# A change to a kernel

A Trainium2 kernel in raw Bass. Each change is traced through the code before it is run; then its result is given, and at the end why.

## The inputs

From the reference program:

~~~python
D_MODEL = 1024
BATCH = 1
SEQ = 512
DEPTH = 1
CHUNK = 64
N_META = 16
N_HEADS = 8
HEAD_DIM = 64
V_HEAD_DIM = 2 * HEAD_DIM
ATT_QK = N_HEADS * 2 * HEAD_DIM
ATT_V = N_HEADS * V_HEAD_DIM
CONV_CH = D_MODEL
CONV_K = 31
D_FF = 2816
FFN_CONV_K = 3
QB = 128
NEG_INF = -1e30
IN_COLS = 2 * ATT_QK + ATT_V + 2 * CONV_CH + 2 * D_MODEL
DEPTH_2 = 2
EXPAND = 2
D_MIX = EXPAND * D_MODEL
D_CONV = D_MIX // 2
D_RET = D_MIX - D_CONV
CONV_GROUPS = 8
CONV_K_2 = 3
RET_HEADS = 8
RET_HEAD_DIM = D_RET // RET_HEADS
CHUNK_2 = 128
ROPE_BASE = 10000.0
NORM_EPS = 1e-6
IN_COLS_2 = 4 * D_CONV + 4 * D_RET
_drawn_inputs = setup_inputs
def setup_inputs(seed=0):
    out = dict(first_inputs(seed))
    for name, value in second_inputs(seed + 1).items():
        if name != "x":
            out[name + "_2"] = value
    return out
def setup_inputs(seed=0):
    import zlib
    import numpy as np
    out = dict(_drawn_inputs(seed))
    spreads = {}
    factors = {'conv_ln_b': 3.718}
    for name, (base, spread) in spreads.items():
        noise = np.random.default_rng([zlib.crc32(name.encode()), seed]).standard_normal(out[name].shape)
        drawn = base * np.exp(spread * noise) if base else spread * noise
        out[name] = __import__('jax').numpy.asarray(drawn.astype(out[name].dtype))
    for name, factor in factors.items():
        out[name] = (out[name] * factor).astype(out[name].dtype)
    return out
~~~

## The kernel

This version passes the check below. Parts that the changes do not touch are left out, as marked.

~~~python
import concourse.bass as bass
from concourse import mybir
from contextlib import ExitStack
class Count:
    def __init__(self, sem):
        self.sem, self.n = sem, 0
    def up(self, by):
        self.n += by
        return (self, self.n)
def flat(tokens):
    for t in tokens:
        if isinstance(t, list):
# ... lines 13 to 18 left out
    def put(self, after, emit, mark=True):
# ... lines 20 to 28 left out
        for after, emit, sem, by in self.ops:
# ... lines 30 to 41 left out
):
    F = mybir.dt.float32
    R = mybir.dt.float32r
# ... lines 45 to 48 left out
    D = 1024
# ... lines 50 to 58 left out
    EPS = 1e-6
# ... lines 60 to 62 left out
    with ctx:
# ... lines 64 to 86 left out
        WHI = [at(f"whi{i}", [128, 1024], R, o_whi + 4096 * i) for i in range(3)]
        WLO = [at(f"wlo{i}", [128, 1024], R, o_wlo + 4096 * i) for i in range(3)]
# ... lines 89 to 115 left out
        nst = const("nst", [128, 16])
        na = const("na", [128, 16])
        nx = const("nx", [128, 16])
        rcol = const("rcol", [128, 16])
        ast = const("ast", [128, 8, 8])
        ss = const("ss", [128, 16])
# ... lines 122 to 129 left out
        M = at("m", [128, KT, TQ], F, o_u)
        MLO = at("mlo", [128, KT, TQ], R, o_u)
        K = at("k", [128, NH, T1], F, o_k)
        MHI = at("mhi", [128, KT, T1], R, o_k)
# ... lines 134 to 155 left out
        ps_h = ctx.enter_context(nc.psum_tensor("ps", [128, 4096], F))
        P = ps_h[:, :]
# ... lines 158 to 160 left out
        def mm(after, o, w, m, start, stop_, mark=False):
            return pe.put(after, lambda e: e.matmul(o, w, m, start=start, stop=stop_), mark)
        def mm_on(after, o, w, m, start, stop_, mark=False):
            return pe.put(after, lambda e: e.matmul(o, w, m, start=start, stop=stop_, skip_group_check=True), mark)
        def tr(after, o, i, mark=False):
# ... lines 166 to 168 left out
        def act(after, o, i, func, **kw):
            return ac.put(after, lambda e: e.activation(o, i, func, **kw))
        def tt(after, o, a, b, op):
            return dv.put(after, lambda e: e.tensor_tensor(o, a, b, op))
        def ts(after, o, a, s1, op0, s2=None, op1=None):
            if op1 is None:
                return dv.put(after, lambda e: e.tensor_scalar(o, a, s1, None, op0))
            return dv.put(after, lambda e: e.tensor_scalar(o, a, s1, s2, op0, op1))
# ... lines 177 to 250 left out
        def part(w, c0, at_):
            unit(cols(w, c0), BY_K if len(at_) == 2 else SEVEN)
            place.extend(at_)
# ... lines 254 to 282 left out
        before = [max((r for r in range(s) if place[r] == place[s]), default=None) for s in range(len(slots))]
# ... lines 284 to 327 left out
        def split_hi(s):
# ... lines 329 to 336 left out
            hi = WHI[place[s]][:, 0:n].rearrange("p (k c) -> p k c", k=k1 - k0)
            lo = WLO[place[s]][:, 0:n].rearrange("p (k c) -> p k c", k=k1 - k0)
# ... lines 339 to 342 left out
        def split_lo(s):
            u, box, last = slots[s]
            hi, lo, raw, t_hi = halves[s]
# ... lines 346 to 390 left out
        def products(slot, ks, xh, xl, xtok, dst, after, first, last, base=0):
            hi, lo, t_w = slot
            token = None
            for n, k in enumerate(ks):
                for c, parts in enumerate(dst):
                    wh, wl = hi[:, base + n, 128 * c:128 * c + 128], lo[:, base + n, 128 * c:128 * c + 128]
                    for i, (w, m) in enumerate(((wh, xh), (wh, xl), (wl, xh))):
                        for j, (o, a, b) in enumerate(parts):
                            begins = first and n == 0 and i == 0
                            ends = last and n == len(ks) - 1 and i == 2
# ... lines 401 to 408 left out
                            t = mm(wait, o, w, m[:, k, a:b], begins, ends, mark=end)
# ... lines 410 to 422 left out
        def tile(n, xh, xl, xtok, x0=0, midway=None):
            p = next_pair()
            z, dst = tile_dst(p, n, x0)
            slot = take()
# ... lines 427 to 455 left out
        def whole():
# ... lines 457 to 490 left out
            t_e = act([t_s], nx[:, 8:9], ss[:, 4:5], ACT.Sqrt)
# ... lines 492 to 496 left out
            def square_x(t):
                src = XT[:, t - 1, :] if t else XM[0:NM, :]
                n = 128 if t else NM
                t_sq[t] = act([t_x[t], t_sq.get(t - 2, t_e)], JUNK[t % 2][0:n, :], src, ACT.Square, accum_out=ss[0:n, t:t + 1])
# ... lines 501 to 516 left out
            def scale_tokens(part):
                ts_ = PARTS_X[part][1]
                c = slice(ts_[0], ts_[-1] + 1)
                t = ts([[t_sq[t] for t in ts_]], nx[:, c], ss[:, c], 1.0 / D, ALU.mult, EPS, ALU.add)
                t_r = rsqrt_act([t], rcol[:, c], nx[:, c], na[:, c])
                return [ts([t_r, t_id], DG[0:128 if t else NM, t, 0:128 if t else NM], ident[0:128 if t else NM, 0:128 if t else NM],
                           rcol[0:128 if t else NM, t:t + 1], ALU.mult) for t in ts_]
            def spread_tokens(part, d, bank):
                x, ts_ = PARTS_X[part]
                c = 512 * bank
                for t, tok in zip(ts_, d):
                    n = 128 if t else NM
                    tb = mm([tok, t_ones, claim(bank)], P[:, c:c + n], ones[0:n, :], DG[0:n, t, 0:n], True, True, mark=True)
# ... lines 530 to 548 left out
            def start():
# ... lines 550 to 600 left out
                act([t_e], nx[:, 9:10], nx[:, 8:9], ACT.Sigmoid)
# ... lines 602 to 643 left out
            def conv_tap(f, j, t_u):
                src = U[:, f, 14 + j:14 + j + TQ]
                w = cv[:, f, j:j + 1]
                if j == 0:
                    t_conv[f] = ts([t_u, t_vec], C[:, f, :], src, w, ALU.mult, cv[:, f, CB:CB + 1], ALU.add)
# ... lines 649 to 667 left out
            for j in range(4):
# ... lines 669 to 677 left out
                for c, (z, t, banks) in enumerate(zs):
# ... lines 679 to 726 left out
            for h in range(NH):
                z, t, banks = tile(TQ, NHI, NLO, xtok, Q0)
                t_q[h] = act([t], Q[:, h, :], z, ACT.Copy, scale=0.125)
# ... lines 730 to 733 left out
            for i in range(2):
                t = tt([t_lm], LAM[:, 2 * i, :], LAM[:, 2 * i, :], LAM[:, 2 * i + 1, :], ALU.mult)
                t_l = dv.put([t], lambda e, i=i: e.tensor_reduce(na[:, i:i + 1], LAM[:, 2 * i, :], AX.X, ALU.add))
            t_e = act([t_l], nx[:, 0:2], na[:, 0:2], ACT.Exp)
            t = tt([t_e], neglam, nx[:, 1:2], nx[:, 0:1], ALU.subtract)
            t_lam = ts([t], neglam, neglam, -LAM_INIT, ALU.add)
            t_ws = ts([t_vec], wsub, cf[:, 176:177], 1.0 - LAM_INIT, ALU.mult)
            s = {}
            z3 = P[:, 3072 + 256:3072 + 770]
            def ln_mean():
                mm([t_sum[0], claim(6)], z3[:, 0:256], ones_d, LNS[:, 0:256], True, True)
                s["mean"] = mm([claim(7)], z3[:, 256:TQ], ones_d, LNS[:, 256:TQ], True, True, mark=True)
            def ln_centre(fs):
                for f in fs:
                    if f < KT:
                        t_conv[f] = tt([s["mean"], t_conv[f]], C[:, f, :], C[:, f, :], z3, ALU.subtract)
                        s["q", f] = act([t_conv[f], s.get(("sq", f - 2))], SQ[f % 2], C[:, f, :], ACT.Square)
                    g = f - 1
                    if g == 0:
                        s["sq", 0] = s["s"] = dv.put([s["q", 0]], lambda e: e.tensor_copy(LNS, SQ[0]))
                    elif g > 0:
                        s["sq", g] = s["s"] = tt([s["q", g], s["s"]], LNS, LNS, SQ[g % 2], ALU.add)
# ... lines 756 to 758 left out
            def ln_var():
                for t, n in enumerate(SIZES):
                    tk = mm([s["s"]] + claim(6), P[0:n, 3072 + t:3073 + t], LNS[:, 128 * t:128 * t + n], ones[:, 0:1], True, True, mark=True)
                tz = vset([], nx[:, 0:5], 1.0)
                a = ts([tk, tz], nx[:, 0:4], P[:, 3072:3076], 1.0 / D, ALU.mult, LN_EPS, ALU.add)
                b = ts([tk, tz], nx[0:2, 4:5], P[0:2, 3076:3077], 1.0 / D, ALU.mult, LN_EPS, ALU.add)
                release([a, b], 6)
                s["v"] = tk
                s["r"] = rsqrt([a, b], rcol[:, 0:5], nx[:, 0:5], na[:, 0:5])
            def ln_bc():
                toks = []
                for t, n in enumerate(SIZES):
                    dg = SQ[t // 4][0:n, 128 * (t % 4):128 * (t % 4) + n]
                    d = ts([s["r"]], dg, ident[0:n, 0:n], rcol[0:n, t:t + 1], ALU.mult)
                    toks.append(mm([d, claim(6, 7)], z3[:, 128 * t:128 * t + n], ones[0:n, :], dg, True, True, mark=True))
                s["rb"] = act([toks], LNR, z3, ACT.Copy)
                release(s["rb"], 6, 7)
            def ln_out(fs):
                for f in fs:
                    t = stt([s["rb"], t_conv[f]], C[:, f, :], C[:, f, :], cv[:, f, CLNW:CLNW + 1], LNR, ALU.mult, ALU.mult)
                    t_conv[f] = act([t], C[:, f, :], C[:, f, :], ACT.Silu, bias=cv[:, f, CLNB:CLNB + 1])
# ... lines 780 to 791 left out
            def mini_scores():
                for h in range(NH):
                    t = mm([mini["b"], t_k] + claim(6), P[0:NM, MB + 4 * h:MB + 4 * h + 4], K[:, h, 0:NM], BDQ[:, h, :], True, True, mark=h == 7)
                mini["s"] = act([t], STS, P[0:NM, MB:MB + 32], ACT.Copy)
            def mini_max():
                t = tr([mini["s"]], P[0:32, MB + 64:MB + 80], STS, mark=True)
                sc = P[0:32, MB + 64:MB + 80]
                t = dv.put([t], lambda e: e.tensor_reduce(nx[0:32, 0:1], sc, AX.X, ALU.max, negate=True))
                mini["e"] = act([t], PW, sc, ACT.Exp, bias=nx[0:32, 0:1], accum_out=na[0:32, 0:1])
            def mini_soft():
                t = recip([mini["e"]], rcol[0:32, 0:1], na[0:32, 0:1])
                u = stt([t_lam, t_cst], nx[0:32, 1:2], cst[0:32, 3:4], neglam[0:32, :], cst[0:32, 2:3], ALU.mult, ALU.add)
                t = tt([t, u], na[0:32, 1:2], rcol[0:32, 0:1], nx[0:32, 1:2], ALU.mult)
                mini["p"] = ts([t], PW, PW, na[0:32, 1:2], ALU.mult)
            def mini_turn():
                t = mm([mini["p"]], P[0:NM, MB + 96:MB + 112], PW, cst[0:32, 4:20], True, True, mark=True)
                mini["a"] = act([t], AM, P[0:NM, MB + 96:MB + 112], ACT.Copy)
            def mini_values():
                for h in range(NH):
                    t = mm([mini["a"], t_v], P[:, MB + 128 + 2 * h:MB + 130 + 2 * h], V[0:NM, 0, 128 * h:128 * h + 128],
# ... lines 812 to 815 left out
            def mini_mean():
                mini["n"] = mm([mini["q"], t_ones], P[:, MB + 160:MB + 176], ones, SQM, True, True, mark=True)
            def mini_norm():
                v, o = ones_d[:, 0:16], ones_d[:, 16:32]
                t = ts([mini["n"]], v, P[:, MB + 160:MB + 176], 1.0 / 128, ALU.mult, EPS, ALU.add)
# ... lines 821 to 832 left out
            for i, (kind, f) in enumerate([("a", f) for f in range(4)] + [("c", f) for f in range(8)] + [("a", f) for f in range(4, 8)]):
                z, t, banks = tile(TQ, NHI, NLO, xtok, Q0, midway.get(i))
# ... lines 835 to 843 left out
                if i in first:
                    first[i]()
            assert not loose
            t_n_used = t
            t_rows = [po.put([t_n_used], lambda e, i=i: e.memset(AT[i][:, 4, :], 0.0)) for i in range(2)]
            t_c = [None] * KT
            def ln_split(fs):
                for f in fs:
                    if f < KT:
                        t_c[f] = [act([t_conv[f], t_n_used], NHI[:, f, 0:TQ], C[:, f, :], ACT.Copy)]
                    g = f - 1
                    if g >= 0:
                        t_c[g].append(tt([t_c[g][0]], CLO[:, g, :], C[:, g, :], NHI[:, g, 0:TQ].bitcast(F), ALU.subtract))
            ln_split(range(4))
            PN = P[:, 0:2048].rearrange("p (g m c) -> p g m c", g=2, m=2)
            PW2 = P[:, 0:2048].rearrange("p (m c) -> p m c", m=2)
            spare = [0]
            def spare_bank():
                spare[0] += t_mini[0] is not None
                return 5 + spare[0] % (2 if quarters else 3)
            t_exp, t_a, t_tr, t_at, t_pv, t_o, t_ft, t_y = {}, {}, {}, {}, {}, {}, {}, {}
# ... lines 865 to 871 stand in the diff
            def where(i):
                return (PN[:, i % 2], 0, [(i % 2 * 2,), (i % 2 * 2 + 1,)]) if ORDER[i % 4] < 3 else (PW2, 496, [(0, 1), (2, 3)])
            def scores(i):
                h, t, nk = head(i)
                sv, c0, banks = where(i)
                col = ast[:, i % 8, :]
                cut = [(0, nk)] if t < 3 else [(0, NM), (NM, nk)]
                toks = []
                for a, b in cut:
                    for m in range(2):
                        r = slice(64 * m, 64 * m + 64)
                        toks.append(mm([t_q[h], t_k[h], claim(*banks[m])], sv[:, m, c0 + a:c0 + b],
                                       Q[r, h, 2 + 128 * t:130 + 128 * t], K[r, h, a:b], True, True, mark=True))
                t_s[i] = toks
            def highest(i):
                h, t, nk = head(i)
                sv, c0, banks = where(i)
                t = vset([t_s[i]], sv[0:64, :, c0 + nk - 64:c0 + nk], -1e30)
                breath()
                t_max[i] = dv.put([t_s[i], t], lambda e: e.tensor_reduce(ast[:, i % 8, 0:2], sv[:, :, c0:c0 + nk], AX.X, ALU.max, negate=True))
            def soften(i):
# ... lines 893 to 897 left out
                for m, buf, used in ((0, P0[i % 3], t_tr.get(i - 3)), (1, P1[i % 2], t_a.get(i - 2))):
                    te = act([tx, used], buf[:, 0:nk], sv[:, m, c0:c0 + nk], ACT.Exp, bias=col[:, m:m + 1], accum_out=col[:, 2 + m:3 + m])
# ... lines 900 to 909 left out
            def turn(i):
# ... lines 911 to 921 left out
                x1 = act([tk, t_pv.get(i - 2)], at_[:, 0:t + 1, :], P[:, 2048:2176 + 128 * t].rearrange("p (j c) -> p j c", c=128), ACT.Copy)
# ... lines 923 to 925 left out
            def values(i):
                h, t, nk = head(i)
                at_, vc = AT[i % 2], slice(128 * h, 128 * h + 128)
                b = spare_bank()
                o = P[:, 512 * b:512 * b + 128]
                mm([t_at[i], t_v[h], claim(b)], o, at_[:, 4, :], V[:, 0, vc], True, False)
                for j in range(t + 1):
                    tk = mm([], o, at_[:, j, :], V[:, 1 + j, vc], False, j == t, mark=j == t)
                t_pv[i] = tk
                rr = ast[:, i % 8, 4:5]
                x1 = act([tk, t_a[i], t_ft.get((h - 2, t))], OS[4 * (h % 2) + t], o, ACT.Copy, scale=rr)
                x2 = act([x1], o, o, ACT.Square, scale=rr, accum_out=ss[:, 4 * (h % 4) + t:4 * (h % 4) + t + 1])
                release(x2, b)
                t_o[h, t] = [x1, x2]
            def head_norm(h):
                c = slice(4 * (h % 4), 4 * (h % 4) + 4)
                t = ts([[t_o[h, j] for j in range(4)]], nx[:, c], ss[:, c], 1.0 / 128, ALU.mult, EPS, ALU.add)
                yield
                t = yield from rsqrt_steps([t], rcol[:, c], nx[:, c], na[:, c])
                t_r2[h] = t
            def head_scale(h):
                for j in range(4):
                    o = OS[4 * (h % 2) + j]
                    t_y[h, j] = act([t_r2[h]], o, o, ACT.Copy, scale=rcol[:, 4 * (h % 4) + j:4 * (h % 4) + j + 1])
# ... lines 950 to 960 left out
            def head_sum(h):
                t_g[h] = a = tt([t_g[h], t_mini[0], t_m[h]], M[:, h, :], M[:, h, :], GA[:, h, :], ALU.add)
                mtok[h] = [act([a, t_sc[h]], MHI[:, h, 0:TQ], M[:, h, :], ACT.Copy)]
            def head_split(h):
                mtok[h].append(tt(mtok[h], MLO[:, h, :], M[:, h, :], MHI[:, h, 0:TQ].bitcast(F), ALU.subtract))
            part = {}
            t_sc = {}
            def conv_out_quarter(h, q):
                if q == 0:
                    part["slot"] = take(0)
                a, n = ((0, 256), (256, 258))[q // 2]
                z = P[:, 3584:3584 + n]
                (t,) = products(part["slot"], range(4 * (q % 2), 4 * (q % 2) + 4), NHI, CLO, t_c, [[(z, a, a + n)]],
# ... lines 974 to 980 left out
            def first_conv(ks):
                if ks[0] == 0:
                    part["slot"] = take(0)
                cuts = ((0, 256, 7), (256, 258, 5))
                for k in ks:
                    for a, n, b in cuts:
                        (part[b],) = products(part["slot"], [k], NHI, CLO, t_c, [[(P[:, 512 * b:512 * b + n], a, a + n)]],
# ... lines 988 to 995 left out
            vset([], nst[:, 0:1], 1.0)
            quarters = [(f, q) for f in range(1, KT) for q in range(4)]
            def attention_step(i):
# ... lines 999 to 1030 left out
                for _ in range(EARLY[i] if i < len(EARLY) else QUARTERS[r] if i < 31 else len(quarters)):
# ... lines 1032 to 1051 left out
            def lead_out(*ks):
                for k in ks:
                    if k % 4 == 0:
                        lead["slot"] = take(0)
                    lead["t"] = list(products(lead["slot"], [k], MHI, MLO, mtok, [d for _, d, _ in lead["zd"]],
# ... lines 1057 to 1060 left out
            def last_head(h):
# ... lines 1062 to 1065 left out
                xs = [slice(2, 256), slice(256, TQ)]
                g = [stt([t_ft[h, 3], t_ws, t_ga[h]], GA[:, h, x], o[:, x.start - 2:x.stop - 2], wsub, GA[:, h, x], ALU.mult, ALU.mult) for x in xs]
                release(g, b)
                xs = [slice(0, 256), slice(256, TQ)]
                a = [tt([t, t_mini[0], t_m[h]], M[:, h, x], M[:, h, x], GA[:, h, x], ALU.add) for t, x in zip(g, xs)]
                hi = [act([t, t_sc[h]], MHI[:, h, x], M[:, h, x], ACT.Copy) for t, x in zip(a, xs)]
                lo = [tt([t], MLO[:, h, x], M[:, h, x], MHI[:, h, x].bitcast(F), ALU.subtract) for t, x in zip(hi, xs)]
                last_tok.extend([[t, u] for t, u in zip(hi, lo)])
# ... lines 1074 to 1079 left out
            t_e = act([t_exp[31]], nst[:, 1:2], nst[:, 0:1], ACT.Sqrt)
# ... lines 1081 to 1088 left out
            c = slice(12, 16)
            v = ts([[t_o[7, j] for j in range(4)]], nx[:, c], ss[:, c], 1.0 / 128, ALU.mult, EPS, ALU.add)
            q = act([v, t_e], na[:, c], nx[:, c], ACT.Sqrt)
# ... lines 1092 to 1094 left out
            t_r2[7] = newton([q, v], rcol[:, c], nx[:, c], na[:, c])
# ... lines 1096 to 1103 left out
            for n, ((z0, d0, b0), (z1, d1, b1)) in enumerate([lead["zd"]] * 2):
                lead["t", n] = list(products(lead["slot"], [7], MHI, MLO, [None] * 7 + [last_tok[n]], [d0[n:n + 1], d1[n:n + 1]], [None] * 2, False, True, base=3))
            lead["t"] = [[lead["t", n][c] for n in range(2)] for c in range(2)]
            mtok[7] = last_tok
# ... lines 1108 to 1116 left out
            def add_square(f, src, after):
                n = src.shape[1]
                a = act([after, sq_used[f % 2]], SQF[f % 2][:, 0:n], src, ACT.Square)
# ... lines 1120 to 1124 left out
            for j in range(4):
                if j == 0:
                    zs = [(z, lead["t"][c], banks) for c, (z, _, banks) in enumerate(lead["zd"])]
                else:
                    zs = two_tiles(([pair_dst(TQ), pair_dst(TQ)], HALVES), MHI, MLO, mtok)
                for c, (z, t, banks) in enumerate(zs):
# ... lines 1131 to 1134 left out
                    b = act([a, t_vec], NHI[:, f, 0:TQ], H[:, f, Q0:T1], ACT.Copy, scale=w)
# ... lines 1136 to 1149 left out
            def ffn_stats():
                for t, n in enumerate(SIZES):
                    tk = mm([t_sum2[0]], P[0:n, t:t + 1], SUM[:, 128 * t:128 * t + n], ones[:, 0:1], True, True, mark=True)
                tz = vset([], nx[:, 0:5], 1.0)
                a = ts([tk, tz], nx[:, 0:4], P[:, 0:4], 1.0 / D, ALU.mult, EPS, ALU.add)
                b = ts([a], nx[0:2, 4:5], P[0:2, 4:5], 1.0 / D, ALU.mult, EPS, ALU.add)
                t = rsqrt([a, b], rcol[:, 0:5], nx[:, 0:5], na[:, 0:5])
                st["d"] = [ts([t], DGF[0:n, i, 0:n], ident[0:n, 0:n], rcol[0:n, i:i + 1], ALU.mult) for i, n in enumerate(SIZES)]
            def ffn_broadcast():
                places = [P[:, 0:128], P[:, 128:256], P[:, 1024:1152], P[:, 1152:1280], P[:, 770:772]]
                for i, n in enumerate(SIZES):
                    tk = mm([st["d"][i]], places[i], ones[0:n, :], DGF[0:n, i, 0:n], True, True, mark=True)
# ... lines 1162 to 1167 left out
            def up_out(z, t, banks, j, atok, jl):
# ... lines 1169 to 1173 left out
                b = act([a, t_vec, y_used[n]], y, zr[:, 0:T2], ACT.Identity, bias=cf[:, 132 + j:133 + j], scale=cf[:, j:j + 1])
# ... lines 1175 to 1204 left out
            def chain(o, i, s1, op0, s2=None, op1=None):
                loose.append(lambda: tb.update(t=ts([tb["t"], t_cst], o, i, s1, op0, s2, op1)))
            def tables():
# ... lines 1208 to 1215 left out
                def sines():
                    t_tab.append(act([tb["t"]], SIN, TB[0], ACT.Sin, scale=cst[:, 1:2]))
                    tb["t"] = act([tb["t"]], TB[2], TB[0], ACT.Sin, scale=0.5)
# ... lines 1219 to 1221 left out
                loose.append(lambda: t_tab.append(ts([tb["t"]], COS, TB[2], 1.0, ALU.add)))
# ... lines 1223 to 1227 left out
            def last_sum(f, after):
                a = act([after, sq_used[f % 2]], SQF[f % 2][:, 0:T2], H[:, f, NM:T1], ACT.Square)
                if f == 0:
                    t_sum2[0] = dv.put([a], lambda e: e.tensor_copy(SUM[:, 0:T2], SQF[0][:, 0:T2]))
                    s_two[0] = sq_used[0] = ts([a], SUM2[:, 0:T2], SQF[0][:, 0:T2], wf2[:, 0:1], ALU.mult)
# ... lines 1233 to 1241 left out
            def down_parts(f):
                hx, w = H[:, f, NM:T1], wfp[:, f:f + 1]
                b = act([t_hsum[f], t_w], NHI[:, f, 0:T2], hx, ACT.Copy, scale=w)
# ... lines 1245 to 1283 left out
            MXH = at("mxh", [128, 16, T2], R, o_c)
# ... lines 1285 to 1288 left out
            MXL = at("mxl", [128, 16, T2], R, o_c + 32768)
# ... lines 1290 to 1298 left out
            OSC, VSC = [at(n, [128, 4, NH], F, o_t + 768 + 128 * i) for i, n in enumerate(("osc", "vsc"))]
# ... lines 1300 to 1311 left out
            XA = [temp(f"xa{i}", [128, T2]) for i in range(2)]
# ... lines 1313 to 1317 left out
            OUT = at("outs", [128, 4, D], F, o_nlo)
            PBC = at("pbc", [128, D], F, o_nhi)
            c_pbc = Count(sem("pbc"))
# ... lines 1321 to 1338 left out
            def layer(l):
# ... lines 1340 to 1422 left out
                def seven(dst, banks, after, hook):
                    s0 = taken[0]
                    taken[0] += 4
                    def slot(i):
# ... lines 1427 to 1475 left out
                mtok = [None] * 16
# ... lines 1477 to 1486 left out
                for p in range(4):
# ... lines 1488 to 1543 left out
                    fin = {}
                    for name, bb in (("v", bv), ("z", bz)):
                        for half in HALVES if name == "v" or p == 0 else []:
                            fill(taken[0] + 1)
                            hi, lo, t_w2 = ready[taken[0]]
# ... lines 1549 to 1582 left out
                    def scores(c):
                        z1, z2 = 512 * r0, 512 * r1
                        for n in range(4):
                            x = slice(128 * n, 128 * n + 128)
                            t = mm([t_rot["k", c], t_rot["q", c], claim(r0)], P[:, z1 + 128 * n:z1 + 128 * n + 128], KR[c][:, x], QR[c][:, x],
# ... lines 1588 to 1597 left out
                    def states(c):
                        z = 512 * r1
                        for n in range(3):
                            t = mm([t_kt[c], t_vt, claim(r1)], P[:, z + 128 * n:z + 128 * n + 128], KTK[:, n, :],
# ... lines 1602 to 1612 left out
                    def mix_values(c):
                        z = 512 * r0
                        for it in range(4):
                            o = P[:, z + 128 * it:z + 128 * it + 128]
                            tk = mm([t_sd[c], t_vt, claim(r0)], o, SD[:, it, :], VTK[:, it, 128 * c:128 * c + 128], True, it == 0, mark=it == 0)
                            if it:
                                tk = mm([t_st[c][it - 1]], o, QR[c][:, 128 * it:128 * it + 128], STATE[:, it - 1, :], False, True, mark=True)
                        qk_used["q", c] = tk
                        sd_used[:] = [tk]
                        h, cc = 2 * p + c, slice(4 * c, 4 * c + 4)
                        t_n = {}
                        def squares(its):
                            for it in its:
                                t_n["s"] = act([tk, t_n.get("s"), st["osc"]], JK, P[:, z + 128 * it:z + 128 * it + 128], ACT.Square,
                                               scale=OSC[:, it, h:h + 1], accum_out=ss[:, 4 * c + it:4 * c + it + 1])
                        def norm_():
                            t = ts([t_n["s"]], nx[:, cc], ss[:, cc], 1.0 / 128, ALU.mult, EPS, ALU.add)
                            t = rsqrt([t], rcol[:, cc], nx[:, cc], na[:, cc])
                            t_n["r"] = tt([t], rcol[:, cc], rcol[:, cc], OSC[:, :, h], ALU.mult)
                        def scale_out():
                            t_yr[c] = [act([t_n["r"]], SD[:, it, :], P[:, z + 128 * it:z + 128 * it + 128], ACT.Copy,
                                           scale=rcol[:, 4 * c + it:4 * c + it + 1]) for it in range(4)]
# ... lines 1635 to 1663 left out
                    pieces = {0: lambda: scores(0), 3: lambda: states(0), 6: lambda: mix_values(0), 13: lambda: turn_back(0), 15: lambda: scores(1),
                              17: lambda: states(1), 20: lambda: mix_values(1), 27: lambda: turn_back(1)}
                    if (l, p) == (1, 0):
                        later_by = {0: 2, 3: 2, 6: 2, 13: 1, 15: 1, 17: 1}
                        pieces = {n + later_by.get(n, 0): f for n, f in pieces.items()}
                    if l:
                        pieces[22] = lambda: after_beats(1, turn_residual(p, 0, r1, t_t))
                        pieces[24] = lambda: after_beats(1, turn_residual(p, 1, r1, t_t))
                    def x_out(c, t, f):
                        def scale():
                            t_xa[c] = tt([t, st["r2"]], XA[c], XA[c], R2, ALU.mult)
                        return [scale]
                    def c_out(c, t, f):
                        w = CW2 + 3 * l
                        pa = PA[c][:, 2:TQ]
                        def meet():
                            t_xa["p", c] = tt([t, t_xa[c], t_pad2], pa, pa, XA[c], ALU.mult)
                        def tap0():
                            t_xa[c] = act([t_xa["p", c]], XA[c], PA[c][:, 0:T2], ACT.Copy, scale=cv[:, f, w:w + 1])
                        def tap(n):
                            t_xa[c] = t_pa[c] = stt([t_xa[c]], XA[c], PA[c][:, n:T2 + n], cv[:, f, w + n:w + n + 1], XA[c], ALU.mult, ALU.add)
                        return [meet, tap0, lambda: tap(1), lambda: tap(2)]
                    def b_out(c, t, f):
                        def meet():
                            t_xa[c] = t_xa["b", c] = tt([t, t_xa[c]], XA[c], XA[c], MXF[:, f, :], ALU.mult)
                        return [meet]
                    def z_out(c, t, f):
                        pa = PA[c][:, 2:TQ]
                        def scale():
# ... lines 1693 to 1695 left out
                        def meet():
                            t_xa[c] = t_pa[c] = tt([t_xa["z", c], t_xa[c]], XA[c], XA[c], pa, ALU.mult)
                        def last():
                            t_mx[f] = tt([t_xa[c], t_xa["b", c]], MXF[:, f, :], XA[c], RB, ALU.mult)
                            xa_used[c] = [t_mx[f]]
                        return [scale, gate, meet, last]
                    early = [(0, 1), (2, 3), (8, 9), (10, 11)]
                    t_xa = {0: None, 1: None}
                    for n, kind in enumerate("xcbz"):
                        fs = [2 * p, 2 * p + 1]
                        if kind == "x":
                            dst, after = XA, [xa_used[c] for c in range(2)]
# ... lines 1708 to 1712 left out
                        def hook(m, n=n):
                            tick(2)
                            if 7 * n + m in pieces:
                                pieces[7 * n + m]()
# ... lines 1717 to 1720 left out
                        if (l, p, n) == (1, 0, 0):
                            zd = [bank_dst(b) for b in sets[0][:2]]
                            for k in range(KT):
                                if k % 4 == 0:
                                    fill(taken[0] + 1)
                                    slot = ready[taken[0]]
                                    taken[0] += 1
                                t = list(products(slot, [k], NHI, NLO, xtok, [d for _, d, _ in zd],
# ... lines 1729 to 1734 left out
                            for c, (z, _, b) in enumerate(zd):
                                t_xa[c] = tt([t[c], st["r2"], xa_used[c]], XA[c], z, R2, ALU.mult)
# ... lines 1737 to 1743 left out
                if l == 0:
                    mix_out(mtok, mix_high, mix_low, sd_used)
                else:
                    last_out(mtok, lambda *ks: (mix_high(*ks), mix_low(*ks)))
            TWO = [slice(0, 256), slice(256, 512)]
            xhalf = [[None] * KT, [None] * KT]
            between = {}
            def out_square(f, z, x, t):
                b = act([t, sq_used[f % 2]], XA[f % 2][:, x], z, ACT.Square)
                if f == 0:
                    sq_used[0] = t_sum2[0] = dv.put([b], lambda e: e.tensor_copy(SUM4, XA[0]))
                else:
                    sq_used[f % 2] = t_sum2[0] = tt([b, t_sum2[0]], SUM4[:, x], SUM4[:, x], XA[f % 2][:, x], ALU.add)
                return b
            def out_keep(f, z, x, t, bank):
                a = act([t], OX[:, f, x], z, ACT.Copy, scale=cv[:, f, POST:POST + 1])
                release(a, bank)
                st["ox", f, x.start] = a
            def mix_out(mtok, mix_high, mix_low, after):
                extra_free.extend(after)
                for j, banks in enumerate(([4, 5], [0, 1], [2, 3])):
                    if j == 0:
                        zs = [bank_dst(b) for b in banks]
                        for n, ks in enumerate(((12, 13), (14, 15), (4, 5), (6, 7))):
                            after_beats(2 * n + 1, lambda ks=ks: mix_high(*ks))
                            after_beats(2 * n + 2, lambda ks=ks: mix_low(*ks))
                        for i, n in enumerate((0, 2, 3, 1)):
                            fill(taken[0] + 1)
                            slot = ready[taken[0]]
                            taken[0] += 1
                            for k in range(4 * n, 4 * n + 4):
                                t = list(products(slot, [k], MXH, MXL, mtok, [d for _, d, _ in zs], [claim(b) for b in banks],
# ... lines 1776 to 1779 left out
                        zs = [(z, t[c], b) for c, (z, _, b) in enumerate(zs)]
                        t_e = act([vset([], nst[:, 0:1], 1.0)], nst[:, 1:2], nst[:, 0:1], ACT.Sqrt)
                    else:
                        zs = two_tiles(([bank_dst(b) for b in banks], [range(4 * i, 4 * i + 4) for i in range(4)]), MXH, MXL, mtok)
                    for c, (z, t, (b,)) in enumerate(zs):
                        f = 2 * j + c
                        t = out_square(f, z, slice(0, T2), t)
                        out_keep(f, z, slice(0, T2), t, b)
# ... lines 1788 to 1790 left out
                def last_pair(n, i, banks, k):
                    dst = [[(P[:, 512 * b:512 * b + 256], 256 * n, 256 * n + 256)] for b in banks]
                    ks = range(4 * i + k, 4 * i + k + 2)
                    return list(products(held[i], ks, MXH, MXL, mtok, dst, [claim(b) for b in banks], i + k == 0, i == 3 and k == 2, base=k))
# ... lines 1795 to 1800 left out
                def means(n, bank):
                    z = 512 * bank
                    for t in (2 * n, 2 * n + 1):
                        tk = mm([t_sum2[0]] + claim(bank), P[:, z + t:z + t + 1], SUM4[:, 128 * t:128 * t + 128], ones[:, 0:1], True, True, mark=True)
                    between["k", n] = tk
                def scales(n, bank):
                    z, c = 512 * bank, slice(2 * n, 2 * n + 2)
                    a = ts([between["k", n]], nx[:, c], P[:, z + 2 * n:z + 2 * n + 2], 1.0 / D, ALU.mult, EPS, ALU.add)
                    release(a, bank)
                    r = act([a, t_e], na[:, c], nx[:, c], ACT.Sqrt)
                    yield
                    a = recip([r], rcol[:, c], na[:, c])
                    yield
                    a = stt([a], na[:, c], rcol[:, c], -0.5, rcol[:, c], ALU.mult, ALU.mult)
                    yield
                    a = tt([a], na[:, c], na[:, c], nx[:, c], ALU.mult)
                    yield
                    a = stt([a], rcol[:, c], na[:, c], 1.5, rcol[:, c], ALU.add, ALU.mult)
                    yield
                    between["d", n] = [ts([a], DG2[:, t, :], ident, rcol[:, t:t + 1], ALU.mult) for t in (2 * n, 2 * n + 1)]
                    yield
                def rows(n, bank):
                    z = 512 * bank
                    for i, t in enumerate((2 * n, 2 * n + 1)):
                        tk = mm([between["d", n][i]] + claim(bank), P[:, z + 128 * i:z + 128 * i + 128], ones, DG2[:, t, :], True, True, mark=True)
# ... lines 1826 to 1828 left out
                def renew(n, f, between_ops=iter(())):
# ... lines 1830 to 1834 left out
                    if 0 <= g < KT:
# ... lines 1836 to 1838 left out
                        b = act([a], NHI[:, g, x], hx, ACT.Copy, scale=cv[:, g, PRE + 1:PRE + 2])
# ... lines 1840 to 1879 left out
            def halves_qk():
# ... lines 1881 to 1884 left out
                def part(n, k):
                    for i, name in enumerate("qk"):
                        dst = [[(P[:, 512 * b + 256 * n:512 * b + 256 * n + 256], 256 * n, 256 * n + 256)] for b in banks[name]]
                        toks[name] = list(products(held[2 * (k // 4) + i], [k], NHI, NLO, xhalf[n], dst, [claim(b) for b in banks[name]],
                                                   k == 0, k == 7, base=k % 4))
# ... lines 1890 to 1915 left out
                def square_sum(f):
                    b = act([t_x[f], sq_used[f % 2]], XA[f % 2], H[:, f, NM:T1], ACT.Square)
                    if f == 0:
                        sq_used[0] = t_sum2[0] = dv.put([b], lambda e: e.tensor_copy(SUM3, XA[0]))
                    else:
                        sq_used[f % 2] = t_sum2[0] = tt([b, t_sum2[0]], SUM3, SUM3, XA[f % 2], ALU.add)
# ... lines 1922 to 1929 left out
                return {name: [(P[:, 512 * b:512 * b + T2], toks[name][c], (b,)) for c, b in enumerate(banks[name])] for name in "qk"}
# ... lines 1931 to 1939 left out
                    release(a, bank)
                    t_xt[t, g] = a
                return leave
            def last_out(mtok, mix_split):
                t_pb = sp.dma([(pe.count, pe.count.n)], PBC, post_norm_2[1:2, :].to_broadcast([128, D]), c_pbc)
                t_e = vset([], nst[:, 0:1], EPS)
                t_e = act([t_e], nst[:, 1:2], nst[:, 0:1], ACT.Sqrt)
                fin = {}
                def part(k, slot, t, g):
                    hi, lo, t_w2 = slot
                    b, w = 2 * t + g, slice(512 * g, 512 * g + 512)
                    for i, (x_, w_) in enumerate(((MXH, hi), (MXL, hi), (MXH, lo))):
                        fin[t, g] = mm([t_w2, mtok[k], claim(b) if k == 0 else None], P[:, 512 * b:512 * b + 512],
                                       x_[:, k, 128 * t:128 * t + 128], w_[:, 0, w], k == 0 and i == 0, k == 15 and i == 2, mark=i == 2)
                for k in range(13):
                    for _ in range(4):
                        tick(2)
                    slot = take()
                    mix_split(*[(4, 5), (6, 7), (12, 13), (14, 15)][k] if k < 4 else ())
                    for t in range(4):
                        for g in range(2):
# ... lines 1961 to 1980 stand in the diff
                        o = OUT[:, t, 128 * f0:128 * f1]
                        a = stt([r, u, [t_xt[t, g] for g in range(2)]], o.rearrange("p (f c) -> p f c", c=128), o.rearrange("p (f c) -> p f c", c=128),
                                rcol[:, t:t + 1], H[:, f0:f1, NM + 128 * t:NM + 128 * t + 128], ALU.mult, ALU.add)
                        finished.append(sp.dma([a], out[0, 128 * t:128 * t + 128, 128 * f0:128 * f1], o, c_out[t + n]))
            sq_last, t_xt = {}, {}
            SUM3, SUM4 = PA[1][:, 2:TQ], PA[0][:, 2:TQ]
            t_pad2 = [vset([t_tab], PA[c][:, 0:2], 0.0) for c in range(2)]
            for l in range(2):
                layer(l)
        whole()
        block = ctx.enter_context(nc.Block())
        @block.tensor
        def _(eng):
            pe.play(eng)
        @block.vector
        def _(eng):
            dv.play(eng)
        @block.scalar
        def _(eng):
            ac.play(eng)
# ... lines 2001 to 2030 left out
def kernel(**inputs):
# ... lines 2032 to 2041 left out
    for i, (shape, dtype) in enumerate(_OUTS):
# ... lines 2043 to 2047 left out
~~~

## The check

Each version is built for the chip and then run in the instruction-level simulator with its race detector on. The run must end, and the outputs must be finite and agree with the reference within bounds. A version can fail by a data race, a semaphore race, a deadlock, NaN or inf, wrong values, a read of memory that it has not written, or a refusal by the build. The simulator fills memory that was never written with NaN and refuses most reads of bytes that still belong to an earlier tile.

## Change 1, to the kernel above

~~~diff
--- before.py
+++ after.py
@@ -865,7 +865,7 @@
             t_m, t_s, t_max, mtok = {}, {}, {}, [None] * KT
             ORDER = (1, 2, 0, 3)
             QUARTERS = (0, 1, 1, 2)
-            EARLY = (0, 0, 1, 1)
+            EARLY = (0, 0, 1, 1, 1)
             def head(i):
                 t = ORDER[i % 4]
                 return i // 4, t, NM + 128 * (t + 1)
@@ -1961,20 +1961,35 @@
                             part(k, slot, t, g)
                     done(fin[3, 1])
                 last = [take() for _ in range(3)]
+                def ending(k, slot, t, a, n):
+                    hi, lo, t_w2 = slot
+                    for i, (x_, w_) in enumerate(((MXH, hi), (MXL, hi), (MXH, lo))):
+                        tk = mm([t_w2, mtok[k]], P[:, 1024 * t + a:1024 * t + a + n], x_[:, k, 128 * t:128 * t + 128], w_[:, 0, a:a + n],
+                                False, k == 15 and i == 2, mark=i == 2)
+                    return tk
                 for t in range(4):
-                    for k, g in [(k, g) for k in (13, 14, 15) for g in range(2)] if t < 3 else [(k, g) for g in range(2) for k in (13, 14, 15)]:
-                        part(k, last[k - 13], t, g)
-                    sq, u = [], []
-                    for g in range(2):
-                        b, w = 2 * t + g, slice(512 * g, 512 * g + 512)
-                        z = P[:, 512 * b:512 * b + 512]
-                        sq.append(act([fin[t, g], sq_last.get(g)], XA[g], z, ACT.Square, accum_out=ss[:, b:b + 1]))
-                        sq_last[g] = sq[g]
-                        if g:
-                            a = tt([sq], nx[:, t:t + 1], ss[:, 2 * t:2 * t + 1], ss[:, b:b + 1], ALU.add)
-                            r = act([a, t_e], na[:, t:t + 1], nx[:, t:t + 1], ACT.Sqrt, scale=1.0 / D, bias=nst[:, 0:1])
-                            v = ts([a], nx[:, 8 + t:9 + t], nx[:, t:t + 1], 1.0 / D, ALU.mult, EPS, ALU.add)
-                        u.append(tt([sq[g], t_pb], OUT[:, t, w], z, PBC[:, w], ALU.mult))
+                    pieces = [(0, 512), (512, 512)] if t < 3 else [(0, 512), (512, 256), (768, 256)]
+                    ends = {}
+                    if t < 3:
+                        for k in (13, 14, 15):
+                            for a, n in pieces:
+                                ends[a] = ending(k, last[k - 13], t, a, n)
+                    else:
+                        for a, n in pieces:
+                            for k in (13, 14, 15):
+                                ends[a] = ending(k, last[k - 13], t, a, n)
+                    u, total = [], None
+                    for i, (a, n) in enumerate(pieces):
+                        z = P[:, 1024 * t + a:1024 * t + a + n]
+                        c = 3 * t + i
+                        u.append(tt([ends[a], t_pb], OUT[:, t, a:a + n], z, PBC[:, a:a + n], ALU.mult))
+                        sq_last[i % 2] = q = act([ends[a], sq_last.get(i % 2)], XA[i % 2][:, 0:n], z, ACT.Square, accum_out=ss[:, c:c + 1])
+                        if i:
+                            total = tt([q, total], nx[:, t:t + 1], ss[:, 3 * t:3 * t + 1] if i == 1 else nx[:, t:t + 1], ss[:, c:c + 1], ALU.add)
+                        else:
+                            total = q
+                    r = act([total, t_e], na[:, t:t + 1], nx[:, t:t + 1], ACT.Sqrt, scale=1.0 / D, bias=nst[:, 0:1])
+                    v = ts([total], nx[:, 8 + t:9 + t], nx[:, t:t + 1], 1.0 / D, ALU.mult, EPS, ALU.add)
                     r = newton([r, v], rcol[:, t:t + 1], nx[:, 8 + t:9 + t], na[:, t:t + 1])
                     cuts = [(0, 8)] if t < 3 else [(0, 4), (4, 8)]
                     for n, (f0, f1) in enumerate(cuts):
~~~

### Trace

1. Hunks in order.
 - Hunk 1: `EARLY` grows from four entries to five, so index 4 takes its count from `EARLY` instead of `QUARTERS`. It touches how many convolution quarters `attention_step(4)` issues.
 - Hunk 2a: a new `ending` replaces `part` for k = 13, 14, 15. It touches P columns `1024 * t + a`, that is banks 2t and 2t+1, with no `claim`.
 - Hunk 2b: token tile t = 3 is cut into pieces (0, 512), (512, 256) and (768, 256). The last two both lie in bank 7.
 - Hunk 2c: the DVE product into `OUT` now waits on `ends[a]` and `t_pb`, where the old one waited on `sq[g]` and `t_pb`. The ACT square waits on `ends[a]`.
 - Hunk 2d: the `ss` column becomes `3 * t + i`, the sum builds up in `nx[:, t]`, and the square root and `v` move out of the loop.

2. Hunk 1, counted. The list is `quarters = [(f, q) for f in range(1, KT) for q in range(4)]`; with D = 1024 and 128-wide tiles KT is 8, giving 28 entries. The loop is `for _ in range(EARLY[i] if i < len(EARLY) else QUARTERS[r] if i < 31 else len(quarters))`. If r is i % 4, the old counts are 0+0+1+1 for i = 0..3, six rounds of 0+1+1+2 = 24 for i = 4..27, and 0+1+1 for i = 28..30. That is 28 exactly. The new count is 29, so the visit at i = 30 would find an empty list. Whether that matters depends on r and on the loop body, and both are in lines left out (999 to 1030 and 1032 onward). A guard there would make it harmless. This place stays open and carries no verdict.

3. `ending`, addresses. At t = 0, a = 0, n = 512 the output is P[0:512], bank 0. At a = 512 it is P[512:1024], bank 1. At t = 3, a = 0 it is P[3072:3584], bank 6. At a = 512, n = 256 it is P[3584:3840], and at a = 768 it is P[3840:4096]. The last column is 4095 of 4096, so nothing is out of bounds, and each output is at most one bank. `w_[:, 0, a:a + n]` selects the same weight columns as the old `w = slice(512 * g, ...)`.

4. Does the accumulation survive without `start`? For k = 0 `part` still issues `k == 0 and i == 0` over 512 columns of every bank, and k = 1..12 add on. The `ending` matmuls pass `False`, so by the Trainium skill's page on PSUM they add where the bits are set, and the bits are set over all 512 columns. The stop flag comes at k == 15, i == 2 on each piece, and that page says `last_mm` has no observable effect on the chip. For t = 3 the group was opened 512 wide and is closed in two 256-wide parts through `mm`, which lacks `skip_group_check=True`. How the group check treats that is not visible, so no verdict rests on it. The values add up correctly.

5. Statistic columns. `c = 3 * t + i` gives 0,1; 3,4; 6,7; 9,10,11, all within `ss` [128, 16]. At i = 1 the sum reads `ss[:, 3 * t]` and `ss[:, c]`. It waits on `q`, the second square, and on `total`, the first square. At t = 3, i = 2 it reads `nx[:, 3:4]` plus column 11 and waits on `q` and the previous sum. Every read has its writer in the wait list. The square root and `v` both wait on the final `total`. `nx[:, 8 + t]` is written up to column 11, as before. This part is sound.

6. Scratch `XA`. At t = 3, i = 2 the square writes XA[0][:, 0:256] after `sq_last.get(0)`, the square of piece 0. All these writers are on ACT and each waits on its predecessor. `OUT[:, t, a:a + n]` takes disjoint columns, and the final `stt` waits on `r` and every entry of `u`. Nothing is lost in SBUF.

7. Now the removed wait. Before:
 `u.append(tt([sq[g], t_pb], OUT[:, t, w], z, PBC[:, w], ALU.mult))`
 The DVE read of bank 2t+g waited for the ACT square of that bank. After:
 `u.append(tt([ends[a], t_pb], OUT[:, t, a:a + n], z, ...))`
 `q = act([ends[a], sq_last.get(i % 2)], XA[i % 2][:, 0:n], z, ACT.Square, ...)`
 Question: does anything still separate the two reads of `z`? The DVE wait names the matmul and the PBC load. The ACT wait names the same matmul and an earlier square. Neither names the other. At t = 0, a = 0 both are released by the same PE completion and both read bank 0 on all 128 partitions. The Trainium skill's PSUM page states that two engines on one bank and quadrant at once raise `PSUM_COLLISION`, with a ScalarE read against a VectorE read included. A 512-column read lasts hundreds of nanoseconds on either engine, so the two overlap unless a queue happens to be late. The suspicion does not close.

8. Does PE also meet a reader? Take t = 3. The loop is `for a, n in pieces: for k in (13, 14, 15): ends[a] = ending(...)`. PE issues nine matmuls into P[3584:3840] and marks every third, the last included, then nine more into P[3840:4096] with waits only on `t_w2` and `mtok[k]`, both met long ago. `ends[512]` releases the DVE product and the ACT square on P[3584:3840], columns 0..255 of bank 7. PE meanwhile writes columns 256..511 of bank 7 on the same partitions. Disjoint columns do not help, since the same page says to guard by bank and quadrant and not by address. No `claim`, `release` or token holds the second nine matmuls back.

9. Size of that window. Nine 256-column matmuls last roughly a microsecond even when warm, and the two readers of the middle piece become ready at the beginning of it. DVE may still be busy with piece 0, and ACT with its square. A delay of one such instruction need not carry both readers past the nine matmuls, and nothing in the waits guarantees that it does.

10. Contrast with the version before. There t = 3 ran g = 0 in bank 6 and then g = 1 in bank 7, so reads of 6 met writes of 7, and within a bank ACT preceded DVE through `sq[g]`. Both forms of separation are gone, and no other token in the new lines takes their place.

11. Operand legality. The DVE `tt` has one PSUM input, `z`, and one SBUF input, `PBC`. Its output is SBUF. The ACT square reads PSUM and writes SBUF. The 256-column slices are fp32 and aligned. PBC is written by the DMA behind `t_pb`, which is still waited on. No refusal follows from these.

12. Weighing. Numerics, columns and scratch hold, and no new wait can form a cycle. The unordered ACT and DVE reads of one bank occur for every piece. The PE writes into bank 7 beside reads of its first half occur at t = 3. Both are conflicts over a PSUM bank that no semaphore orders. The quarter count of step 2 could stop the build earlier, but it turns on lines not shown. The forecast is a PSUM bank conflict between engines that nothing orders.

Verdict before the run: it fails with a data race (chance of passing: 14 in 100).

### Result

The version failed with a data race.

~~~text
PsumBankConflict: PSUM bank conflict (core 0): DVE READ(ps) and the earlier Activation READ(ps) both use PSUM bank 0, partitions 0-31, and nothing orders them: the earlier instruction is Activation instruction #1590 and engine DVE is only synchronized with Activation instructions through #1589.
Prior Instruction I-22298 : ACT Activation wait:S[pe]>=1524 out=[dt.float32@xa0_183_set:[[512, 128], [1, 512]], dt.float32@ss_81_set:[[16, 128], [1, 1]]] in=[dt.float32@ps_set:[[4096, 128], [1, 512]], 0, 1, 0] func=ActivationFunctionType.Square  update:S[act]++1
Current Instruction I-19174 : DVE TensorTensor wait:S[pbc]>=16 out=[dt.float32@outs_189_set:[[4096, 128], [1, 512]]] in=[dt.float32@ps_set:[[4096, 128], [1, 512]], dt.float32@pbc_190_set:[[1024, 128], [1, 512]]] op=AluOpType.mult  update:S[dve]++1
~~~

## Trying a fix

Step 7 found it: the message's prior instruction, Activation #1590, is the square into `xa0`; the current DVE multiply waits for the matmul and for `pbc`, not for that square, and knows Activation through #1589. Both read bank 0. Step 8's bank 7 overlap is mended too, along with product-before-next-square order there.

~~~diff
--- before.py
+++ after.py
@@ -1979,10 +1979,11 @@
                             for k in (13, 14, 15):
                                 ends[a] = ending(k, last[k - 13], t, a, n)
+                        ends[512] = ends[768]
                     u, total = [], None
                     for i, (a, n) in enumerate(pieces):
                         z = P[:, 1024 * t + a:1024 * t + a + n]
                         c = 3 * t + i
-                        u.append(tt([ends[a], t_pb], OUT[:, t, a:a + n], z, PBC[:, a:a + n], ALU.mult))
-                        sq_last[i % 2] = q = act([ends[a], sq_last.get(i % 2)], XA[i % 2][:, 0:n], z, ACT.Square, accum_out=ss[:, c:c + 1])
+                        sq_last[i % 2] = q = act([ends[a], sq_last.get(i % 2), u[-1] if a % 512 else None], XA[i % 2][:, 0:n], z, ACT.Square, accum_out=ss[:, c:c + 1])
+                        u.append(tt([q, t_pb], OUT[:, t, a:a + n], z, PBC[:, a:a + n], ALU.mult))
                         if i:
                             total = tt([q, total], nx[:, t:t + 1], ss[:, 3 * t:3 * t + 1] if i == 1 else nx[:, t:t + 1], ss[:, c:c + 1], ALU.add)
~~~

Each product now waits for the square of its piece. In bank 7 both pieces wait for the last matmul, and the third square waits for the second product, so every pair of engines there is ordered. All waits point to operations put earlier, so no cycle arises. The group opened 512 wide and closed in two parts is the remaining risk; the failed run had built, which makes a build refusal unlikely. Chance of passing: 90 in 100.

The patched version stopped with an error in the simulator.

~~~text
RuntimeError: I-14507: start=False matmul into ps outside an open accumulation group in that PSUM bank (none started, already stopped, or the data belongs to another group): missing start=True?
~~~

### A second try, on top of the first

The first try's cause was right, and the reported unordered reads of bank 0 no longer stop the run; a fault they hid now shows. In bank 7 `part` opened one group at k == 0. For t = 3, `ending` closes it at k == 15, i == 2 of piece (512, 256). The nine matmuls of piece (768, 256) follow with `start=False`, and I-14507 is likely the first of them: the group is already stopped. The split of the matmul spans in `pieces` set this off. A repair that keeps `mm`, which lacks `skip_group_check=True`, must give each bank one closing matmul, its last. Since both readers already wait for the whole bank, 512-wide matmuls in bank 7 supply that, matching the width `part` opened. The split reader pieces stay.

~~~diff
--- before.py
+++ after.py
@@ -1976,8 +1976,8 @@
                                 ends[a] = ending(k, last[k - 13], t, a, n)
                     else:
-                        for a, n in pieces:
+                        for a, n in ((0, 512), (512, 512)):
                             for k in (13, 14, 15):
                                 ends[a] = ending(k, last[k - 13], t, a, n)
-                        ends[512] = ends[768]
+                        ends[768] = ends[512]
                     u, total = [], None
                     for i, (a, n) in enumerate(pieces):
~~~

Banks 6 and 7 now get the same 512-wide closing matmuls as the kernel before the change, one stop per bank, so no matmul meets a closed group. `ends[768]` is the completion of the same last matmul, which both bank 7 readers need. The reader order of the first try stays. What remains is a fault after this point in the run, such as in the columns of `ss`, and step 5 found those sound. Chance of passing: 92 in 100.

The patched version passed the check.

The first try ran the reader order with the split matmuls and stopped at the group check; the 512-wide matmuls ran only together with the reader order. The patched version was not run on a chip. No run tried the 256-wide matmuls with the stop moved to the last one, so that repair is untested. The patch cures the conflict by real waits. It gives up the 256-wide matmuls, their overlap with the readers in bank 7, and the product's freedom to start before its square. `EARLY` and the three reader pieces stay. No other printed place needs mending.

## Why change 1 failed

Two engines must not use one bank and quadrant of PSUM at once, reads against reads included; the rule comes from the message and from the Trainium skill's PSUM page. Before the change, `sq[g]` in the wait list of the DVE product kept the two reads of `z` apart.

The second rule is the simulator's: a `start=False` matmul without `skip_group_check=True` needs an open group in its bank. The message lists three cases without choosing one; by the printed flags it is the stopped group, since the stop of piece (512, 256) comes before the matmuls of piece (768, 256) in the same bank. By the same page the stop flag has no observable effect on the chip, so that second fault lies in the check's model of the group. The read conflict does exist on the chip: the page measured a ScalarE read overlapping a VectorE read raising the collision, with the data mostly read wrong.

The trace in hindsight. Step 7 decided the first run. Step 8's second conflict, PE writing columns 256..511 of bank 7 beside reads of columns 0..255, was never reported; in the patched version the readers of bank 7 wait for its last matmul. Step 4 left the group check open, and that point stopped the first try: the build accepted the split group, and the simulator refused it. Its finding that the values add up concerns the chip's arithmetic and did not settle the check. Step 2 rested on lines not printed; the patched version keeps the five-entry `EARLY`, so the 29th count does no harm under the check.

To carry over. When a change replaces a wait on another engine's read by a wait on the shared producer, check whether that wait was also the only thing keeping two engines' reads of one PSUM bank apart. When it also splits a matmul that lacks `skip_group_check=True`, check that each bank's group is stopped only by its last matmul.
